# A change to a kernel

A Trainium2 kernel in Tile. Each change is traced through the code before it is run; then its result is given, and at the end why.

## The inputs

From the reference program:

~~~python
D_MODEL = 1024
BATCH = 1
SEQ = 512
DEPTH = 1
MEM_LEN = 256
CONV_W = D_MODEL
CONV_K = 3
SB_HEADS = 8
SB_HEAD_DIM = 128
SB_W = SB_HEADS * SB_HEAD_DIM
Q_BLOCK = 128
X_HEADS = 4
X_HEAD_DIM = D_MODEL // X_HEADS
D_FF = 2816
RMS_EPS = 1e-6
PROJ_SIZES = (CONV_W, CONV_W, CONV_W, SB_W, SB_W, SB_W, D_MODEL, D_MODEL)
kernel_name = 'hybrid_conv_stickbreak_macaron_layer'
_drawn_inputs = setup_inputs
def setup_inputs(seed: int = 0) -> dict:
    key = jax.random.key(seed)
    ks = jax.random.split(key, 21)
    f32 = jnp.float32
    def dense(k, shape):
        return jax.random.normal(k, shape, f32) * (shape[0] ** -0.5)
    def gain(k):
        return 1.0 + 0.01 * jax.random.normal(k, (D_MODEL,), f32)
    return {
        'x': jax.random.normal(ks[0], (BATCH, SEQ, D_MODEL), f32),
        'mem': jax.random.normal(ks[1], (BATCH, MEM_LEN, D_MODEL), f32),
        'g_ffn1': gain(ks[2]),
        'w_ffn1_gu': dense(ks[3], (D_MODEL, 2 * D_FF)),
        'w_ffn1_down': dense(ks[4], (D_FF, D_MODEL)),
        'g_mix': gain(ks[5]),
        'w_in': dense(ks[6], (D_MODEL, sum(PROJ_SIZES))),
        'b_gate': 0.01 * jax.random.normal(ks[7], (2 * D_MODEL,), f32),
        'conv_w': jax.random.normal(ks[8], (CONV_K, CONV_W), f32) * (CONV_K ** -0.5),
        'w_conv_out': dense(ks[9], (CONV_W, D_MODEL)),
        'w_attn_out': dense(ks[10], (SB_W, D_MODEL)),
        'w_o': dense(ks[11], (D_MODEL, D_MODEL)),
        'g_cross': gain(ks[12]),
        'g_mem': gain(ks[13]),
        'w_cq': dense(ks[14], (D_MODEL, D_MODEL)),
        'w_ckv': dense(ks[15], (D_MODEL, 2 * D_MODEL)),
        'w_co': dense(ks[16], (D_MODEL, D_MODEL)),
        'g_ffn2': gain(ks[17]),
        'w_ffn2_gu': dense(ks[18], (D_MODEL, 2 * D_FF)),
        'w_ffn2_down': dense(ks[19], (D_FF, D_MODEL)),
        'g_final': gain(ks[20]),
    }
def setup_inputs(seed=0):
    import zlib
    import numpy as np
    out = dict(_drawn_inputs(seed))
    spreads = {}
    factors = {'g_ffn1': 8.0,
     'g_mix': 6.147,
     'b_gate': 33.378,
     'g_cross': 64.0,
     'g_mem': 64.0,
     'g_ffn2': 64.0,
     'g_final': 34.837}
    for name, (base, spread) in spreads.items():
        noise = np.random.default_rng([zlib.crc32(name.encode()), seed]).standard_normal(out[name].shape)
        drawn = base * np.exp(spread * noise) if base else spread * noise
        out[name] = __import__('jax').numpy.asarray(drawn.astype(out[name].dtype))
    for name, factor in factors.items():
        out[name] = (out[name] * factor).astype(out[name].dtype)
    return out
~~~

## The kernel

This version passes the check below. Parts that the changes do not touch are left out, as marked.

~~~python
from contextlib import ExitStack, contextmanager
import concourse.bass as bass
import concourse.tile as tile
from concourse import mybir
from concourse._compat import with_exitstack
from concourse.masks import make_identity
F32 = mybir.dt.float32
F32R = mybir.dt.float32r
I32 = mybir.dt.int32
AF = mybir.ActivationFunctionType
ALU = mybir.AluOpType
AX = mybir.AxisListType
P = 128
S = 512
D = 1024
KC = D // P
M = 256
FF = 2816
FC = FF // P
HEADS = 8
XH = 4
EPS = 1e-6
G_FFN1, G_MIX, G_CROSS, G_MEM, G_FFN2 = (8 * i for i in range(5))
B_GC, B_GS = 40, 48
CW = 56
NCONST = 80
BLOCKS = tuple((n, min(512, FF - n)) for n in range(0, FF, 512))
def _pairs():
    out = []
    for n, w in BLOCKS:
        c, m = n // P, w // P // 2
        out += [(c + j, c + m + j) for j in range(m)]
    return out
PAIRS = _pairs()
UP = (1, 2, 5, 3, 6, 7, 4)
DOWN = (1, 5, 6, 3, 7, 2, 4)
BANK = {1: "A", 2: "B", 3: "C", 4: "A", 5: "C", 6: "A", 7: "A"}
OPENS = (1, 2, 5)
SIDE = (1, 2, 4, 7, 6, 5, 3)
WIDE = 1408
AHEAD = 2
UNITS_AHEAD, LOADS_AHEAD = 4, 5
@with_exitstack
def layer_kernel(ctx, tc, xt, xr, memt, consts, g_final, w_gu1, w_dn1, w_dt1, w_qk, w_v, w_cx, w_cb, w_gate,
                 w_mix, w_o, w_ck, w_cv, w_cq, w_co, w_gu2, w_dn2, w_dt2, out):
    nc = tc.nc
    cpool = ctx.enter_context(tc.tile_pool(name="cpool", bufs=1))
    spool = ctx.enter_context(tc.tile_pool(name="spool", bufs=4))
    psum = ctx.enter_context(tc.tile_pool(name="psum", bufs=8, space=bass.MemoryType.PSUM))
    dram = ctx.enter_context(tc.tile_pool(name="dram", bufs=1, space=bass.MemoryType.DRAM))
    kept = ctx.enter_context(tc.tile_pool(name="kept", bufs=1))
    KEPT = dict(x1=((P, 1024), 4), whi=((P, 1024), 3), wlo=((P, 1024), 3), E=((P, 4, S), 2), A=((P, S), 8),
                first=((P, 1024), 2))
    pools = {}
    def kept_tile(tag, dt=F32):
        shape, n = KEPT[tag]
        return kept.tile(list(shape), dt, tag=tag, name=nm(tag), bufs=n)
    @contextmanager
    def phase(**bufs):
        with ExitStack() as s:
            for name, n in bufs.items():
                pools[name] = s.enter_context(tc.tile_pool(name=nm(name), bufs=n, reuse_waits="tile"))
            yield
    names = {}
    def nm(base):
        names[base] = names.get(base, 0) + 1
        return f"{base}{names[base]}"
    def act_tile(dt=F32):
        return pools["a"].tile([P, S], dt, tag="a", name=nm("a"))
    def front():
        out = [(kept_tile("A", F32R), kept_tile("A", F32R)) for _ in range(4)]
        for _ in range(2):
            t = kept_tile("E", F32R)
            out += [(t[:, 0, :], t[:, 1, :]), (t[:, 2, :], t[:, 3, :])]
        return out
    def wide_tile(dt=F32):
        return pools["a"].tile([P, WIDE], dt, tag="Z", name=nm("w"), bufs=3)
    def bank(shape=(P, S)):
        return psum.tile(list(shape), F32, tag="ps", name=nm("ps"))
    def zbank():
        return psum.tile([P, S], F32, tag="ps", name=nm("z"))
    cst = cpool.tile([P, NCONST], F32, name="cst")
    def col(base, i):
        return cst[:, base + i:base + i + 1]
    ident = cpool.tile([P, P], F32, name="ident")
    ones = cpool.tile([P, P], F32, name="ones")
    nc.gpsimd.memset(ones, 1.0)
    scratch = spool.tile([P, 1], F32, tag="scratch", name="scratch", bufs=1)
# ... lines 89 to 94 left out
    def dma(out_, in_, queue="sync", **kw):
        engine = getattr(nc, queue)
        if queue in last:
            with tc.issue_after(last[queue].ins):
                last[queue] = engine.dma_start(out=out_, in_=in_, **kw)
        else:
            last[queue] = engine.dma_start(out=out_, in_=in_, **kw)
    def mul(out_, a, b):
        nc.vector.tensor_tensor(out=out_, in0=a, in1=b, op=ALU.mult)
    def split_hi(hi, src, scale=None):
        if scale is None:
            nc.scalar.activation(hi, src, AF.Copy)
        else:
            nc.scalar.activation(hi, src, AF.Copy, scale=scale)
    def split_lo(lo, src, hi, scale=None):
        if scale is None:
            nc.vector.tensor_tensor(out=lo, in0=src, in1=hi.bitcast(F32), op=ALU.subtract)
        else:
            nc.vector.scalar_tensor_tensor(out=lo, in0=src, scalar=scale, in1=hi.bitcast(F32),
                                           op0=ALU.mult, op1=ALU.subtract)
    def split(src, scale=None, room=None):
        hi, lo = room or (act_tile(F32R), act_tile(F32R))
        split_hi(hi, src, scale)
        split_lo(lo, src, hi, scale)
        return hi, lo
    def split_narrow(src, scale=None):
        t = act_tile(F32R)
        hi, lo = t[:, :M], t[:, M:]
        split_hi(hi, src, scale)
        split_lo(lo, src, hi, scale)
        return hi, lo
    def split_some(src, c):
        hi = act_tile(F32R)
        lo = act_tile(F32R)
        split_hi(hi[:, c], src[:, c])
        split_lo(lo[:, c], src[:, c], hi[:, c])
        return hi, lo
    def mm3(ps, wh, wl, xh, xl, first, last, **kw):
        nc.tensor.matmul(ps, wh, xh, start=first, stop=False, **kw)
        nc.tensor.matmul(ps, wh, xl, start=False, stop=False, **kw)
        nc.tensor.matmul(ps, wl, xh, start=False, stop=last, **kw)
    prog = []
    def step(fn, block=None, half=0, width=P):
        prog.append((fn, block, half, width))
# ... lines 139 to 145 left out
        def load():
            block = blocks[len(raws)]
            raws.append([])
            for half in range(2):
                raw = kept_tile("x1")
                dma(raw, block[:, half * 1024:(half + 1) * 1024])
                raws[-1].append(raw)
        def prepare(n):
            _, block, half, width = prog[n]
            at = next(i for i, b in enumerate(blocks) if b is block)
            while len(raws) < min(at + 2, len(blocks)):
                load()
            hi, lo = kept_tile("whi", F32R), kept_tile("wlo", F32R)
            src = raws[at][half]
            split_hi(hi, src)
            split_lo(lo, src, hi)
            parts[n] = tuple(t.rearrange("p (k c) -> p k c", c=width) for t in (hi, lo))
# ... lines 163 to 174 left out
    held = []
    def evacuate(fn):
        if held:
            held.append(fn)
        else:
            fn()
    def hold():
        held.append(None)
    def release():
        fns = held[1:]
        held.clear()
        for fn in fns:
            fn()
    def tile_step(block, half, xs, evac, n=S, k0=0, ktot=KC, box=None):
        box = {} if box is None else box
        def fn(hi, lo):
            nk = hi.shape[1]
            if k0 == 0:
                box["ps"] = bank((P, n))
            ps = box["ps"]
            for k in range(nk):
                mm3(ps, hi[:, k, :], lo[:, k, :], *xs[k0 + k], k0 + k == 0, k0 + k == ktot - 1)
            if k0 + nk == ktot:
                evacuate(lambda: evac(ps))
        step(fn, block, half)
# ... lines 200 to 216 left out
    class Norm:
        def __init__(self, n=S, room=act_tile):
            self.n, self.acc, self.room = n, None, room
        def square(self, h):
            sq = self.room()[:, :self.n]
            nc.scalar.activation(sq, h, AF.Square)
            return sq
        def add(self, h):
            sq = self.square(h)
            if self.acc is None:
                self.acc = sq
            else:
                nc.vector.tensor_tensor(out=self.acc, in0=self.acc, in1=sq, op=ALU.add)
        def reduce(self, last=None):
            nt = self.n // P
            ps = zbank()
            parts = [self.acc] if last is None else [self.acc, last]
            for part in parts:
                for t in range(nt):
                    nc.tensor.matmul(ps[:, t:t + 1], part[:, t * P:(t + 1) * P], ones[:, 0:1],
                                     start=part is self.acc and t == 0, stop=part is parts[-1],
                                     skip_group_check=True)
            self.newton(ps[:, :nt])
        def newton(self, sums):
            nt = self.n // P
            v = spool.tile([P, nt], F32, tag="nv", name=nm("nv"))
            nc.vector.tensor_scalar(out=v, in0=sums, scalar1=1.0 / D, scalar2=EPS, op0=ALU.mult, op1=ALU.add)
            yi = spool.tile([P, nt], I32, tag="nyi", name=nm("nyi"))
            nc.vector.tensor_scalar(out=yi, in0=v.bitcast(I32), scalar1=1, scalar2=None,
                                    op0=ALU.logical_shift_right)
            y0 = spool.tile([P, nt], I32, tag="ny0", name=nm("ny0"))
            nc.vector.tensor_scalar(out=y0, in0=yi, scalar1=-1.0, scalar2=float(0x5F3759DF),
                                    op0=ALU.mult, op1=ALU.add)
            y = y0.bitcast(F32)
            for _ in range(3):
                a = spool.tile([P, nt], F32, tag="na", name=nm("na"))
                nc.vector.scalar_tensor_tensor(out=a, in0=y, scalar=-0.5, in1=y, op0=ALU.mult, op1=ALU.mult)
                b = spool.tile([P, nt], F32, tag="nb", name=nm("nb"))
                nc.vector.tensor_tensor(out=b, in0=a, in1=v, op=ALU.mult)
                y2 = spool.tile([P, nt], F32, tag="ny", name=nm("ny"), bufs=8)
                nc.vector.scalar_tensor_tensor(out=y2, in0=b, scalar=1.5, in1=y, op0=ALU.add, op1=ALU.mult)
                y = y2
            self.cols = y
        def diagonal(self):
            self.dg = act_tile(F32R), act_tile(F32R)
            for t in range(self.n // P):
                hi, lo = (d[:, t * P:(t + 1) * P] for d in self.dg)
                y = self.cols[:, t:t + 1]
                nc.vector.tensor_scalar(out=hi, in0=ident, scalar1=y, scalar2=None, op0=ALU.mult)
                nc.vector.scalar_tensor_tensor(out=lo, in0=ident, scalar=y, in1=hi.bitcast(F32),
                                               op0=ALU.mult, op1=ALU.subtract)
        def spread(self, copy=None):
            ps = zbank()[:, :self.n]
            for i, d in enumerate(self.dg):
                nc.tensor.matmul(ps, ones_r, d[:, :self.n], start=i == 0, stop=i == 1)
            self.row = act_tile()[:, :self.n]
            if copy is None:
                nc.vector.tensor_copy(out=self.row, in_=ps)
            else:
                copy(self.row, ps)
        def spread_and_release(self):
            self.diagonal()
            self.spread()
            release()
    class Unit:
        def __init__(self, fn, need=-1):
            self.fn, self.need, self.parts = fn, need, None
    class Plan:
        def __init__(self):
            self.steps, self.units, self.loads, self.loaded = [], [], [], 0
            self.behind = ()
        def step(self, fn):
            self.steps.append((fn, None))
        def load(self, fn):
            self.loads.append(fn)
            return len(self.loads) - 1
        def unit(self, fn, need):
            self.units.append(Unit(fn, need))
            return self.units[-1]
        def start_loads(self, upto):
            while self.loaded < min(upto, len(self.loads)):
                self.loads[self.loaded]()
                self.loaded += 1
        def run(self):
            made = 0
            place = {id(u): n for n, u in enumerate(self.units)}
            for fn, last in self.steps:
                if last is not None:
                    while made < min(place[id(last)] + 1 + UNITS_AHEAD, len(self.units)):
                        x = self.units[made]
                        self.start_loads(x.need + 1 + (LOADS_AHEAD if x.need > 3 else 2) if x.need >= 0 else 0)
                        x.parts = x.fn()
                        made += 1
                fn()
    class Weights:
        STARTS = {"x1": 0, "x2": 3, "x3": 2}
        def __init__(self, plan, tiles, n, chain, tags):
            self.plan, self.src, self.n, self.t, self.at, self.chain, self.tags = plan, tiles, n, {}, {}, chain, tags
            self.size = [q[0].shape[-1] for q in tiles]
        def load(self, x, u):
            def fn():
                t = weight_tile(self.tags[x] + ("b" if u >= 4 and x != "x2" else ""))[:, :self.size[u]]
                dma(t, self.src[u][self.STARTS[x]], "gpsimd" if place in self.plan.behind else "sync")
                self.t[x, u] = t
            place = self.at[x, u] = self.plan.load(fn)
        EARLY = {1: ("x1", 1), 2: ("x2", None), 5: ("x1", "x3", "x1"), 3: ("x3", 1), 6: ("x1", "x1", "x2"),
                 7: ("x3", None), 4: ("x2", None)}
        LATE = {**EARLY, 2: ("x2", "x2", "x1"), 6: ("x1", None), 4: ("x1", None)}
        DMA_ONLY = {**EARLY, 5: ("x1", 2), 6: ("x1", 3), 4: ("x1", None)}
        def unit(self, i, u):
            tiles = [x for x in self.chain[i] if isinstance(x, str)]
            return self.plan.unit(lambda: self.make(i, u), max(self.at[x, u] for x in tiles))
        def make(self, i, u):
            x, *then = self.chain[i]
            x = self.t[x, u]
            parity["n"] += 1
            hi, lo = (weight_tile(tag + ("" if parity["n"] % 5 < 3 else "b"), F32R) for tag in ("whi", "wlo"))
            m = self.size[u]
            split_hi(hi[:, :m], x)
            split_lo(lo[:, :m], x, hi[:, :m])
            if len(then) == 2:
                src, dst = (self.t[k, u] for k in then)
                nc.vector.tensor_tensor(out=dst, in0=dst, in1=src, op=ALU.add)
            elif then[0] is not None:
                dma(x, self.src[u][then[0]], "gpsimd", accum_op=ALU.add)
            return [(hi[:, j:j + self.n], lo[:, j:j + self.n]) for j in range(0, m, self.n)]
    def mm_strassen(ps, sides, units, first, last, **kw):
        parts = [x for u in units for x in u.parts]
        for k, ((ah, al), (bh, bl)) in enumerate(zip(sides, parts)):
            nc.tensor.matmul(ps, ah, bh, start=first and k == 0, stop=False, **kw)
            nc.tensor.matmul(ps, ah, bl, start=False, stop=False, **kw)
            nc.tensor.matmul(ps, al, bh, start=False, stop=last and k == len(parts) - 1, **kw)
    xbufs = dict(x1b=2, x2=3, x3=4, x3b=2, whib=2, wlob=2)
    parity = {"n": 0}
    def weight_tile(tag, dt=F32):
        if tag in KEPT:
            return kept_tile(tag, dt)
        return pools["w"].tile([P, 1024], dt, tag=tag, name=nm(tag), bufs=xbufs[tag])
    def side_tile(dt=F32R):
        return pools["s"].tile([P, 1024], dt, tag="side", name=nm("s"))
    def up(g, r, w_gu, begin, source, norm):
        plan, parts = Plan(), {}
        plan.behind = (4, 5, 6, 7)
        spilled = dram.tile([P, 7, len(PAIRS), 256], F32, name=nm("spilled"))
        def half(t):
            return t.rearrange("p (k c) -> p k c", c=256)
        box = {}
        def operands():
            x = [kept_tile("E") for _ in range(2)]
            box["s3"], box["s4"] = x[0][:, :, 256:], x[1][:, :, :256]
            for k in range(2):
                src = source[:, 4 * k:4 * k + 4, :] if source is not None else x[k]
                box["a11" if k == 0 else "a12"], box["a21" if k == 0 else "a22"] = src[:, :, :256], src[:, :, 256:]
            return x
        def sum_(key, out_, x, g0, y, op):
            box[key] = out_
            for k in range(4):
                nc.vector.scalar_tensor_tensor(out=out_[:, k], in0=box[x][:, k], scalar=col(g, g0 + k), in1=y[:, k],
                                               op0=ALU.mult, op1=op)
        def make_side(i):
            if i == 5:
                t = half(side_tile(F32))
                for k in range(4):
                    nc.scalar.activation(t[:, k], box["a21"][:, k], AF.Copy, scale=col(g, k))
                sum_("v", half(side_tile(F32)), "a22", 4, t, ALU.subtract)
            elif i == 3:
                sum_("w", half(side_tile(F32)), "a11", 0, box["v"], ALU.add)
                sum_("s4", box["s4"], "a12", 4, box["w"], ALU.subtract)
                nc.gpsimd.tensor_tensor(out=box["s3"], in0=box["a11"], in1=box["a21"], op=ALU.subtract)
            src, gains = {1: ("a11", 0), 2: ("a12", 4), 5: ("v", None), 3: ("s4", None), 6: ("w", None),
                          7: ("s3", 0), 4: ("a22", 4)}[i]
            src = box[src]
            hi, lo = (kept_tile("first", F32R), kept_tile("first", F32R)) if i == 1 else (side_tile(), side_tile())
            parts[i] = hi, lo
            if gains is None:
                sign = -1.0 if i in (3, 6) else None
                split_hi(half(hi), src, sign)
                split_lo(half(lo), src, half(hi), sign)
            else:
                for k in range(4):
                    gain = col(g, gains + k)
                    split_hi(half(hi)[:, k], src[:, k], gain)
                    split_lo(half(lo)[:, k], src[:, k], half(hi)[:, k], gain)
            if i == 3:
                norm()
        def evac_of(n):
            a = {}
            def copy(key, ps, scale=1.0, func=AF.Copy):
                a[key] = kept_tile("A")[:, :n]
                nc.scalar.activation(a[key], ps, func, scale=scale)
            def add(key, ps, op):
                nc.vector.tensor_tensor(out=a[key], in0=a[key], in1=ps, op=op)
            def gate(t):
                nc.vector.scalar_tensor_tensor(out=a["g", t], in0=a["g", t], scalar=r.cols[:, t:t + 1],
                                               in1=a.pop(("u", t)), op0=ALU.mult, op1=ALU.mult)
            def evac(i, t, ps):
                t2 = t + 2
                if i == 1:
                    copy(("g", t), ps)
                elif i == 2:
                    add(("g", t), ps, ALU.add)
                    nc.scalar.activation(a["g", t], a["g", t], AF.Silu, scale=r.cols[:, t:t + 1])
                elif i == 5:
                    copy(("u", t2), ps, -1.0)
                elif i == 3:
                    copy(("u", t), ps, -1.0)
                elif i == 6:
                    add(("u", t), ps, ALU.subtract)
                    gate(t)
                elif i == 7:
                    add(("u", t2), ps, ALU.subtract)
                elif i == 4:
                    copy(("g", t2), ps, r.cols[:, t2:t2 + 1], AF.Silu)
                    gate(t2)
            return a, evac
        def turn(a, j, m, place):
            e = kept_tile("E").rearrange("p k (a c) -> p (k a) c", c=256)
            for c, (chunk, order) in enumerate(((j, (2, 3, 0, 1)), (j + m, (0, 1, 2, 3)))):
                ps = bank()
                for n, t in enumerate(order):
                    nc.tensor.transpose(out=ps[:, n * P:(n + 1) * P], in_=a["g", t][:, chunk * P:(chunk + 1) * P],
                                        identity=ident)
                nc.scalar.activation(e[:, 2 * c:2 * c + 2, :].rearrange("p k c -> p (k c)"), ps, AF.Copy)
            nc.vector.tensor_tensor(out=e[:, 4:7:2, :], in0=e[:, 1:4:2, :],
                                    in1=e[:, 0:1, :].to_broadcast([P, 2, 256]), op=ALU.subtract)
            nc.vector.tensor_tensor(out=e[:, 5, :], in0=e[:, 6, :], in1=e[:, 1, :], op=ALU.add)
            nc.vector.tensor_tensor(out=e[:, 7, :], in0=e[:, 5, :], in1=e[:, 2, :], op=ALU.subtract)
            nc.gpsimd.dma_start(out=spilled[:, :, place, :], in_=e[:, 1:, :])
        place, late, row = 0, None, 0
        for b, (_, n) in enumerate(BLOCKS):
            per = 1024 // n
            units = 4 // per
            w = Weights(plan, [[w_gu[row + q * units + u] for q in range(4)] for u in range(units)], n,
                        Weights.EARLY if b else Weights.DMA_ONLY,
                        dict(x1="x2" if b == 1 else "x1", x2="x2" if b > 1 else "x1", x3="x3"))
            row += 4 * units
            for x in w.STARTS:
                for u in range(units):
                    w.load(x, u)
            a, evac = evac_of(n)
            turns = dict(zip((1, 2), late)) if late is not None else {}
            if b == 0:
                plan.step(lambda: begin(plan, operands()))
            banks = {}
            def product(i, us, t, banks, n, evac):
                opens, name = i in OPENS, (BANK[i], t)
                if opens:
                    banks[name] = bank((P, n))
                ps = banks[name]
                sides = [tuple(x[:, k * 256 + t * P:k * 256 + (t + 1) * P] for x in parts[i]) for k in range(4)]
                mm_strassen(ps, sides, us, opens, True, skip_group_check=not opens)
                evac(i, t, ps)
            for p, i in enumerate(UP):
                if p in turns:
                    plan.step(turns[p])
                if b == 0:
                    plan.unit(lambda i=i: make_side(i), -1)
                us = [w.unit(i, u) for u in range(units)]
                for t in range(2):
                    plan.steps.append((lambda i=i, us=us, t=t, banks=banks, n=n, evac=evac:
                                       product(i, us, t, banks, n, evac), us[-1]))
            m = n // P // 2
            late = [lambda a=a, j=j, m=m, p=place + j: turn(a, j, m, p) for j in range(m)]
            place += m
        for job in late:
            plan.step(job)
        plan.run()
        return spilled
    def down(spilled, res, w_dn, w_dt, before, done, between={}):
        plan, n = Plan(), len(PAIRS)
        tiles = [[w_dn[q * (n // 2) + u] for q in range(4)] for u in range(n // 2)] + [[w_dt[q] for q in range(4)]]
        w = Weights(plan, tiles, 512, Weights.LATE, dict(x1="x3", x2="x2", x3="x1"))
        banks = {}
        def side(i, a, m):
            box = {}
            def load():
                box["raw"] = side_tile(F32)[:, :m * 256]
                dma(box["raw"], spilled[:, SIDE.index(i), a:a + m, :].rearrange("p n c -> p (n c)"))
            def make():
                sign = -1.0 if i == 6 else None
                hi, lo = (side_tile(F32R)[:, :m * 256] for _ in range(2))
                split_hi(hi, box["raw"], sign)
                split_lo(lo, box["raw"], hi, sign)
                return hi, lo
            return plan.unit(make, plan.load(load))
        def evac(i, t, ps):
            t2 = t + 2
            tok, half, f = {1: (t, 0, 0.5), 2: (t, 0, 0.5), 5: (t2, 1, -0.5), 3: (t, 1, -0.5), 6: (t, 1, -0.5),
                            7: (t2, 1, -0.5), 4: (t2, 0, 0.5)}[i]
            o = res(tok, half)
            nc.vector.scalar_tensor_tensor(out=o, in0=ps.rearrange("p (m c) -> p m c", c=P), scalar=f, in1=o,
                                           op0=ALU.mult, op1=ALU.add)
            done(i, t)
        def product(i, sd, us, a, m, t):
            opens, name = i in OPENS, (BANK[i], t)
            if opens and a == 0:
                banks[name] = bank()
            ps = banks[name]
            sides = [tuple(x[:, k * 256 + t * P:k * 256 + (t + 1) * P] for x in sd.parts) for k in range(m)]
            mm_strassen(ps, sides, us, opens and a == 0, a + m == n, skip_group_check=not opens)
            if a + m == n:
                evac(i, t, ps)
        cuts = list(range(0, n, 4))
        order = [(i, a) for i in DOWN[:2] for a in cuts[:-1]] + [(i, cuts[-1]) for i in DOWN[:2]]
        order += [(i, a) for i in DOWN[2:] for a in cuts]
        for place, (i, a) in enumerate(order):
            if place == 0:
                plan.step(before)
            m = min(a + 4, n) - a
            parts = range(a // 2, (a + m + 1) // 2)
            for x, first in (("x1", 1), ("x3", 5), ("x2", 2)):
                if i == first:
                    for u in parts:
                        w.load(x, u)
            sd = side(i, a, m)
            us = [w.unit(i, u) for u in parts]
            for t in range(2):
                plan.steps.append((lambda i=i, sd=sd, us=us, a=a, m=m, t=t: product(i, sd, us, a, m, t), us[-1]))
            if (i, a) in between:
                plan.step(between[i, a])
        plan.run()
    h_all = cpool.tile([P, KC, S // P, P], F32, name="h")
    h = [h_all[:, k].rearrange("p t c -> p (t c)") for k in range(KC)]
    def residual(tok, half):
        return h_all[:, 4 * half:4 * half + 4, tok, :]
    r1, rm = Norm(), Norm()
    xm, room = [None] * KC, []
    def load_x(plan, x):
        def quarter(k, s_):
            dma(x[k][:, :, s_:s_ + 256], xt[4 * k:4 * k + 4, :, s_:s_ + 256].rearrange("k p s -> p k s"))
        dma(cst, consts)
        quarter(0, 0)
        plan.start_loads(2)
        quarter(1, 0)
        plan.start_loads(4)
        quarter(0, 256)
        quarter(1, 256)
    def squares_of(tok, half, sums):
        sq = side_tile(F32)[:, :S]
        nc.scalar.activation(sq.rearrange("p (k c) -> p k c", c=P), residual(tok, half), AF.Square,
                             accum_out=sums[:, 4 * half + tok:4 * half + tok + 1])
    def add_halves(sums, n=4):
        both = spool.tile([P, n], F32, tag="both", name=nm("both"))
        nc.vector.tensor_tensor(out=both, in0=sums[:, :n], in1=sums[:, 4:4 + n], op=ALU.add)
        return both
    def norm1():
        dma(h_all, xr, "gpsimd")
        sums = spool.tile([P, 8], F32, tag="sums1", name="sums0", bufs=2)
        for tok in range(4):
            for half in range(2):
                squares_of(tok, half, sums)
        r1.newton(add_halves(sums))
    turned = {}
    def turn_tokens(ms, ts):
        for m in ms:
            if m not in turned:
                turned[m] = bank()
        for t in ts:
            for m in ms:
                nc.tensor.transpose(out=turned[m][:, t * P:(t + 1) * P], in_=h_all[:, m, t, :], identity=ident)
    def split_turned(ms):
        for m in ms:
            ps = turned.pop(m)
            xm[m] = split(ps, col(G_MIX, m), room[(m + 4) % KC])
            nc.scalar.activation(h[m], ps, AF.Copy)
    with phase(s=12, w=1):
        spilled = up(G_FFN1, r1, w_gu1, load_x, None, norm1)
        sums = spool.tile([P, 8], F32, tag="sums1", name="sums1", bufs=2)
        def squares(i, t):
            part = {2: (t, 0), 3: (t, 1), 7: (t + 2, 1), 4: (t + 2, 0)}.get(i)
            if part is not None:
                squares_of(*part, sums)
        def upper():
            room.extend(front())
            for m in range(4, KC):
                turn_tokens([m], range(4))
                split_turned([m])
        down(spilled, residual, w_dn1, w_dt1, lambda: None, squares,
             {(2, 8): upper, (4, 4): lambda: turn_tokens(range(4), (0, 1))})
        rm.newton(add_halves(sums))
    mixer_pools = phase(a=43, c=1)
    mixer_pools.__enter__()
    fence = pools["c"].tile([P, S], F32, name="fence")
    ceil = pools["c"].tile([P, S], F32, name="ceil")
    ones_r = pools["c"].tile([P, P], F32R, name="ones_r")
    negones = pools["c"].tile([P, P], F32R, name="negones")
    negtri = pools["c"].tile([P, P], F32R, name="negtri")
    nc.vector.tensor_scalar(out=ones_r, in0=ones, scalar1=1.0, scalar2=None, op0=ALU.mult)
    def late_constants():
        nc.gpsimd.memset(fence, 1.0)
        nc.gpsimd.affine_select(out=fence[:, :P], in_=fence[:, :P], pattern=[[1, P]], compare_op=ALU.is_gt,
                                fill=0.0, base=0, channel_multiplier=-1)
        nc.gpsimd.affine_select(out=fence[:, 2 * P:], in_=fence[:, 2 * P:], pattern=[[1, 2 * P]],
                                compare_op=ALU.is_gt, fill=0.0, base=-P, channel_multiplier=-1)
        tri = act_tile()[:, :P]
        nc.gpsimd.affine_select(out=tri, in_=ones, pattern=[[-1, P]], compare_op=ALU.is_ge, fill=0.0,
                                base=0, channel_multiplier=1)
        nc.vector.tensor_scalar(out=negones, in0=ones, scalar1=-1.0, scalar2=None, op0=ALU.mult)
        nc.vector.tensor_scalar(out=negtri, in0=tri, scalar1=-1.0, scalar2=None, op0=ALU.mult)
        nc.vector.tensor_scalar(out=ceil, in0=fence, scalar1=1.0e4, scalar2=-1.0e4, op0=ALU.mult, op1=ALU.add)
    row2 = act_tile()
    qk = {}
    def ev_q(hd, ps):
        f = act_tile()
        nc.vector.scalar_tensor_tensor(out=f, in0=ps, scalar=float(P) ** -0.5, in1=rm.row,
                                       op0=ALU.mult, op1=ALU.mult)
        qk["q", hd] = split(f)
    def ev_k(hd, ps):
        f = act_tile()
        mul(f, ps, rm.row)
        qk["k", hd] = split(f)
    qk_blocks = [w_qk[hd] for hd in range(HEADS)]
    def q_step(hd):
        tile_step(qk_blocks[hd], 0, xm, lambda ps: ev_q(hd, ps))
    def k_step(hd):
        tile_step(qk_blocks[hd], 1, xm, lambda ps: ev_k(hd, ps))
    vs = {}
    def values(half):
        def ev(t, ps):
            vs[half, t] = split(ps, rm.cols[:, t:t + 1])
        rows_steps(w_v[half], xm, 4, ev)
    places = {0: (0, slice(0, S), slice(0, S)), 1: (1, slice(P, S), slice(P, S)),
              2: (2, slice(0, 256), slice(256, S)), 3: (2, slice(256, S), slice(256, S))}
    spans = {0: slice(0, S), 1: slice(P, S), 2: slice(0, S)}
    starts = {0: 0, 1: S, 2: 896}
    regions = {0: slice(0, S), 1: slice(S, 896), 2: slice(896, WIDE)}
    fenced = {0: P, 1: P, 2: S}
    zs, sps, ys, yc = {}, {}, [], []
    def scores(hd):
        qh, ql = qk.pop(("q", hd))
        kh, kl = qk.pop(("k", hd))
        z = zs[hd] = {b: zbank() for b in (2, 1, 0)}
        for j in (3, 2, 1, 0):
            b, c, cq = places[j]
            ck = slice(j * P, (j + 1) * P)
            mm3(z[b][:, c], kh[:, ck], kl[:, ck], qh[:, cq], ql[:, cq], j != 2, True, skip_group_check=j == 2)
        t = wide_tile()
        for b in (2, 1, 0):
            nc.scalar.activation(t[:, regions[b]], z[b][:, spans[b]], AF.Abs)
        nc.scalar.activation(t, t, AF.Exp, scale=-1.0)
        nc.scalar.activation(t, t, AF.Ln, bias=1.0)
        for b in (2, 1, 0):
            tb = t[:, regions[b]]
            nc.vector.scalar_tensor_tensor(out=tb, in0=z[b][:, spans[b]], scalar=0.0, in1=tb,
                                           op0=ALU.max, op1=ALU.add)
            f = fenced[b]
            mul(tb[:, :f], tb[:, :f], fence[:, :f])
        hi, lo = wide_tile(F32R), wide_tile(F32R)
        split_hi(hi, t)
        split_lo(lo, t, hi)
        later = act_tile()
        nc.vector.tensor_tensor(out=later[:, 256:], in0=t[:, 896:1152], in1=t[:, 1152:], op=ALU.add)
        after1 = split_some(later, slice(256, S))
        nc.vector.tensor_tensor(out=later[:, 256:], in0=later[:, 256:], in1=t[:, 640:896], op=ALU.add)
        nc.vector.tensor_copy(out=later[:, P:256], in_=t[:, S:640])
        after0 = split_some(later, slice(P, S))
        sps[hd] = t, (hi, lo), (after0, after1)
    av = {}
    def sticks(hd):
        z = zs.pop(hd)
        t, sp, after = sps.pop(hd)
        for b in (2, 1, 0):
            if b == 2:
                sums = [(slice(256, S), negtri, sp, slice(1152, WIDE)), (slice(0, 256), negones, sp, slice(1152, WIDE)),
                        (slice(0, 256), negtri, sp, slice(896, 1152))]
            else:
                c = slice((b + 1) * P, S)
                sums = [(c, negones, after[b], c), (spans[b], negtri, sp, regions[b])]
            for co, lhs, src, ci in sums:
                for part in range(2):
                    nc.tensor.matmul(z[b][:, co], lhs, src[part][:, ci], start=False,
                                     stop=part == 1 and lhs is negtri, skip_group_check=True)
            f = slice(spans[b].start, spans[b].start + fenced[b])
            nc.vector.tensor_tensor(out=z[b][:, f], in0=z[b][:, f], in1=ceil[:, :fenced[b]], op=ALU.min)
# ... lines 691 to 711 left out
    def ev_cc(ps):
        cv["t"] = act_tile()
        mul(cv["t"], ps, row2)
    def ev_cx(c, ps):
        p = cv["t"]
        mul(p, ps, p)
        s = act_tile()
        nc.vector.tensor_scalar(out=s, in0=p, scalar1=col(CW, 16 + c), scalar2=None, op0=ALU.mult)
        nc.vector.scalar_tensor_tensor(out=s[:, 1:], in0=p[:, :S - 1], scalar=col(CW, 8 + c), in1=s[:, 1:],
                                       op0=ALU.mult, op1=ALU.add)
        nc.vector.scalar_tensor_tensor(out=s[:, 2:], in0=p[:, :S - 2], scalar=col(CW, c), in1=s[:, 2:],
                                       op0=ALU.mult, op1=ALU.add)
        mul(s, s, rm.row)
        cv["s"] = s
    def ev_cb(late, ps):
        s = cv["s"]
        mul(s, ps, s)
        yc.append(s if late else split(s))
    gates = {}
    def ev_gate(m, j, ps, sig=True):
        t = act_tile()
        mul(t, ps, rm.row)
        gates[m, j] = t
        if sig:
            sigmoid(m, j)
    def sigmoid(m, j):
        nc.scalar.activation(gates[m, j], gates[m, j], AF.Sigmoid, bias=col((B_GC, B_GS)[j], m))
    gate_blocks = [w_gate[m] for m in range(KC)]
    def gate_step(m, j, sig=True):
        tile_step(gate_blocks[m], j, xm, lambda ps: ev_gate(m, j, ps, sig))
    LATE = 5
    step(hold)
    first = {}
    def first_part(j, ks, hi=None, lo=None):
        if hi is not None:
            first[j] = bank(), hi, lo
        ps, hi, lo = first[j]
        for k in ks:
            mm3(ps, hi[:, k, :], lo[:, k, :], *xm[k], k == 4, k == 3)
        if ks[0] == 0:
            evacuate(lambda: (ev_q, ev_k)[j](0, ps))
    step(lambda: turn_tokens(range(4), (2,)))
    step(lambda hi, lo: first_part(0, range(4, KC), hi, lo), qk_blocks[0], 0)
    def lower():
        turn_tokens(range(4), (3,))
        split_turned(range(4))
# ... lines 758 to 784 left out
    def split_late(i):
        for lst in (ys, yc):
            t = kept_tile("first", F32R) if i == 0 else None
            lst[i] = split(lst[i], room=None if t is None else (t[:, :S], t[:, S:]))
    for m in range(1, KC):
        gate_step(m, 0)
# ... lines 791 to 794 left out
    def ev_conv_out(m, ps):
        mul(gates[m, 0], gates[m, 0], ps)
    def ev_attn_out(m, ps):
        g, f = gates.pop((m, 1)), gates.pop((m, 0))
        mul(g, g, ps)
        nc.vector.tensor_tensor(out=f, in0=f, in1=g, op=ALU.add)
        mg.append(split(f))
# ... lines 802 to 806 left out
    def after_mixer(m, ps):
        nc.vector.tensor_tensor(out=h[m], in0=ps, in1=h[m], op=ALU.add)
        if not xc:
            room[:] = front()
        xc.append(split(h[m], col(G_CROSS, m), room[m]))
        rc.add(h[m])
    mx, rmem = [], Norm(M)
    def load_mem():
        for half in range(2):
            t = kept_tile("x1").rearrange("p (k c) -> p k c", c=M)
            dma(t, memt[:, half * 1024:(half + 1) * 1024].rearrange("p (k c) -> p k c", c=M))
            mx.append(t)
    def split_mem():
        raw = list(mx)
        mx.clear()
        for k in range(KC):
            t = raw[k // 4][:, k % 4, :]
            mx.append(split_narrow(t, col(G_MEM, k)))
            rmem.add(t)
# ... lines 826 to 838 left out
    def scales():
        rc.reduce()
        for name, f in (("pos", float(M) ** -0.5), ("neg", -float(M) ** -0.5)):
            scl[name] = spool.tile([P, 4], F32, tag=name, name=name, bufs=1)
            nc.vector.tensor_scalar(out=scl[name], in0=rc.cols, scalar1=f, scalar2=None, op0=ALU.mult)
    def ev_ck(ps):
        f = act_tile()[:, :M]
        mul(f, ps, rmem.row)
        kts.append(split_narrow(f))
# ... lines 848 to 856 left out
    def ev_cq(c, ps):
        cq[c] = split(ps)
    cq_blocks = [w_cq[u] for u in range(XH)]
    def cq_steps(hd):
        for j in range(2):
            tile_step(cq_blocks[hd], j, xc, lambda ps, c=2 * hd + j: ev_cq(c, ps))
    def softmax(hd):
        for two in range(2):
            sc = zbank()
            for i in range(2):
                t = 2 * two + i
                tc_ = slice(t * P, (t + 1) * P)
                for c in range(2):
                    qh, ql = cq[2 * hd + c]
                    mm3(sc[:, i * M:(i + 1) * M], qh[:, tc_], ql[:, tc_], *kts[2 * hd + c], c == 0, c == 1)
            mxt = spool.tile([P, 2], F32, tag="mxt", name=nm("mxt"))
            nc.vector.reduce_max(out=mxt, in_=sc.rearrange("p (i m) -> p i m", m=M), axis=AX.X)
            nb = spool.tile([P, 2], F32, tag="nb1", name=nm("nb1"))
            mul(nb, mxt, scl["neg"][:, 2 * two:2 * two + 2])
            e = act_tile()
            sm = spool.tile([P, 2], F32, tag="sm", name=nm("sm"))
            for i in range(2):
                nc.scalar.activation(e[:, i * M:(i + 1) * M], sc[:, i * M:(i + 1) * M], AF.Exp, bias=nb[:, i:i + 1],
                                     scale=scl["pos"][:, 2 * two + i:2 * two + i + 1], accum_out=sm[:, i:i + 1])
            rec = spool.tile([P, 2], F32, tag="rec", name=nm("rec"))
            nc.vector.reciprocal(out=rec, in_=sm)
            for i in range(2):
                half = e[:, i * M:(i + 1) * M]
                nc.vector.tensor_scalar(out=half, in0=half, scalar1=rec[:, i:i + 1], scalar2=None, op0=ALU.mult)
                es[hd, 2 * two + i] = half
    def turn(hd):
        pt = [bank(), bank()]
        for t in range(4):
            for mc in range(2):
                nc.tensor.transpose(out=pt[mc][:, t * P:(t + 1) * P], in_=es[hd, t][:, mc * P:(mc + 1) * P],
                                    identity=ident)
        pts[hd] = [split(ps) for ps in pt]
    def mix(hd):
        for c in range(2):
            po = bank()
            dcol = hd * 2 + c
            vc = slice((dcol % 4) * P, (dcol % 4 + 1) * P)
            for mc in range(2):
                vh, vl = vm[dcol // 4, mc]
                mm3(po, vh[:, vc], vl[:, vc], *pts[hd][mc], mc == 0, mc == 1)
            os_[dcol] = split(po)
    def cross_values(half):
        def ev(t, ps):
            vm[half, t] = split(ps, rmem.cols[:, t:t + 1])
        rows_steps(w_cv[half], mx, 2, ev)
    cq_steps(0)
    cq_steps(1)
    step(lambda: softmax(0))
    cross_values(0)
    step(lambda: turn(0))
    step(lambda: softmax(1))
    cq_steps(2)
    step(lambda: mix(0))
    step(lambda: turn(1))
    step(lambda: softmax(2))
    cq_steps(3)
    step(lambda: mix(1))
    step(lambda: turn(2))
    step(lambda: softmax(3))
    cross_values(1)
    step(lambda: turn(3))
    step(lambda: mix(2))
    step(lambda: mix(3))
    rf = Norm(room=lambda: kept_tile("A"))
    def after_cross(m, ps):
        nc.vector.tensor_tensor(out=h[m], in0=ps, in1=h[m], op=ALU.add)
        rf.add(h[m])
    for i in range(KC // 2):
        block = w_co[i]
        for j in range(2):
            tile_step(block, j, os_, lambda ps, m=2 * i + j: after_cross(m, ps))
    run()
    mixer_pools.__exit__(None, None, None)
    with phase(s=12, w=1):
        spilled = up(G_FFN2, rf, w_gu2, lambda plan, x: None, h_all.rearrange("p k t c -> p k (t c)"), rf.reduce)
        gain = kept_tile("E").rearrange("p k c -> p (k c)")[:, :D]
        nc.sync.dma_start(out=gain, in_=g_final.partition_broadcast(P))
        sums2 = spool.tile([P, 8], F32, name="sums2", bufs=1)
        def turn_back():
            for m in range(KC):
                ps = bank()
                for t in range(4):
                    nc.tensor.transpose(out=ps[:, t * P:(t + 1) * P], in_=h[m][:, t * P:(t + 1) * P],
                                        identity=ident)
                nc.scalar.activation(h[m], ps, AF.Copy)
        def squares2(i, t):
            part = {2: (t, 0), 3: (t, 1), 7: (t + 2, 1), 4: (t + 2, 0)}.get(i)
            if part is not None:
                squares_of(*part, sums2)
            if i in (2, 4):
                finish(part[0])
        def finish(tok):
            ro = Norm(P)
            both = spool.tile([P, 1], F32, tag="both", name=nm("both"))
            nc.vector.tensor_tensor(out=both, in0=sums2[:, tok:tok + 1], in1=sums2[:, 4 + tok:5 + tok], op=ALU.add)
            ro.newton(both)
            for half in (1, 0):
                c = slice(half * 512, (half + 1) * 512)
                o, gh = residual(tok, half), gain[:, c].rearrange("p (k c) -> p k c", c=P)
                if half:
                    mul(o, o, gh)
                    nc.scalar.activation(o, o, AF.Copy, scale=ro.cols)
                else:
                    nc.vector.scalar_tensor_tensor(out=o, in0=o, scalar=ro.cols, in1=gh, op0=ALU.mult,
                                                   op1=ALU.mult)
                nc.sync.dma_start(out=out[tok][:, c].rearrange("p (k c) -> p k c", c=P), in_=o)
        down(spilled, residual, w_dn2, w_dt2, turn_back, squares2)
def _tiles(w):
    import numpy as np
    k, n = w.shape
    return np.ascontiguousarray(
        w.reshape(k // P, P, n // 256, 2, P).transpose(2, 1, 3, 0, 4).reshape(n // 256, P, -1))
def _paired(a, b):
    import numpy as np
    k, n = a.shape
    both = np.stack([w.reshape(k // P, P, n // P, P).transpose(2, 1, 0, 3) for w in (a, b)], axis=2)
    return np.ascontiguousarray(both.reshape(n // P, P, -1))
def _quads(w, k1, k2, n1, n2, two):
    import numpy as np
    out = []
    for ks, (n, m) in ((k1, n1), (k1, n2), (k2, n2), (k2, n1)):
        q = np.stack([w[c * P:(c + 1) * P, n:n + m] for c in ks])
        out.append(q.reshape(len(ks) // two, two, P, m).transpose(0, 2, 1, 3).reshape(-1, P, two * m))
    return np.concatenate(out)
def _up(w):
    import numpy as np
    k1, k2 = range(KC // 2), range(KC // 2, KC)
    return np.concatenate([_quads(w, k1, k2, (n, m), (FF + n, m), 1024 // m) for n, m in BLOCKS])
def _down(w):
    k1, k2 = ([p[i] for p in PAIRS] for i in range(2))
    even = len(PAIRS) // 2 * 2
    return (_quads(w, k1[:even], k2[:even], (0, 512), (512, 512), 2),
            _quads(w, k1[even:], k2[even:], (0, 512), (512, 512), 1))
def _halves(w):
    import numpy as np
    n = w.shape[1] // 512
    return np.ascontiguousarray(w.reshape(2, 4, P, n, 512).transpose(3, 0, 2, 1, 4).reshape(n, 2, P, 2048))
def kernel(**inputs):
    import numpy as np
    import concourse.bacc as bacc
    from concourse.bass_utils import run_bass_kernel_spmd
    i = {k: np.asarray(v) for k, v in inputs.items()}
    cb, cc, cx, q, k, v, gc, gs = (i["w_in"][:, D * n:D * (n + 1)] for n in range(8))
    def chan(a):
        return a.reshape(-1, P).T
    consts = np.concatenate(
        [chan(i[n]) for n in ("g_ffn1", "g_mix", "g_cross", "g_mem", "g_ffn2", "b_gate")]
        + [chan(i["conv_w"])], axis=1)
    dn1, dt1 = _down(i["w_ffn1_down"])
    dn2, dt2 = _down(i["w_ffn2_down"])
    arrays = {
        "xt": i["x"][0].T.reshape(KC, P, S),
        "xr": i["x"][0].reshape(S // P, P, KC, P).transpose(1, 2, 0, 3),
        "memt": i["mem"][0].T.reshape(KC, P, M).transpose(1, 0, 2).reshape(P, KC * M),
        "consts": consts,
        "g_final": i["g_final"].reshape(1, D),
        "w_gu1": _up(i["w_ffn1_gu"]),
        "w_dn1": dn1,
        "w_dt1": dt1,
        "w_qk": _paired(q, k),
        "w_v": _halves(v),
        "w_cx": _paired(cc, cx),
        "w_cb": _tiles(cb),
        "w_gate": _paired(gc, gs),
        "w_mix": _paired(i["w_conv_out"], i["w_attn_out"]),
        "w_o": _tiles(i["w_o"]),
        "w_ck": _tiles(i["w_ckv"][:, :D]),
        "w_cv": _halves(i["w_ckv"][:, D:]),
        "w_cq": _tiles(i["w_cq"]),
        "w_co": _tiles(i["w_co"]),
        "w_gu2": _up(i["w_ffn2_gu"]),
        "w_dn2": dn2,
        "w_dt2": dt2,
    }
    nc = bacc.Bacc("TRN2", target_bir_lowering=False, num_devices=1)
    feed, args = {}, []
    for name, a in arrays.items():
        a = np.ascontiguousarray(a)
        feed[f"in_{name}"] = a
        args.append(nc.dram_tensor(f"in_{name}", a.shape, mybir.dt.from_np(a.dtype), kind="ExternalInput").ap())
    args.append(nc.dram_tensor("out_t", (S // P, P, D), F32, kind="ExternalOutput").ap())
# ... lines 1043 to 1047 left out
~~~

## The check

Each version is built for the chip and then run in the instruction-level simulator with its race detector on. The run must end, and the outputs must be finite and agree with the reference within bounds. A version can fail by a data race, a semaphore race, a deadlock, NaN or inf, wrong values, a read of memory that it has not written, or a refusal by the build. The simulator fills memory that was never written with NaN and refuses most reads of bytes that still belong to an earlier tile. Tile gives a tile its slot at its first write; tiles of one tag take their slots in the order in which the code first writes them, while other ready work may be reordered; a deadlock over slots is found when the kernel is built.

## Change 1, to the kernel above

~~~diff
--- before.py
+++ after.py
@@ -397,7 +397,7 @@
                     gain = col(g, gains + k)
                     split_hi(half(hi)[:, k], src[:, k], gain)
                     split_lo(half(lo)[:, k], src[:, k], half(hi)[:, k], gain)
-            if i == 3:
+            if i == 4:
                 norm()
         def evac_of(n):
             a = {}
@@ -415,13 +415,13 @@
                     copy(("g", t), ps)
                 elif i == 2:
                     add(("g", t), ps, ALU.add)
-                    nc.scalar.activation(a["g", t], a["g", t], AF.Silu, scale=r.cols[:, t:t + 1])
                 elif i == 5:
                     copy(("u", t2), ps, -1.0)
                 elif i == 3:
                     copy(("u", t), ps, -1.0)
                 elif i == 6:
                     add(("u", t), ps, ALU.subtract)
+                    nc.scalar.activation(a["g", t], a["g", t], AF.Silu, scale=r.cols[:, t:t + 1])
                     gate(t)
                 elif i == 7:
                     add(("u", t2), ps, ALU.subtract)
~~~

### Trace

1. The hunks, in order.
 - `make_side`: `norm()` now runs at the end of `make_side(4)`, not `make_side(3)`. This touches `r.cols`, spool tiles, "side" tiles in the first layer half, one "ps" bank and the accumulator of tag "A" in the last.
 - `evac` at i == 2 loses the Silu on `a["g", t]`.
 - `evac` at i == 6 gains that Silu between the subtraction into `a["u", t]` and `gate(t)`.

2. Is `r.cols` set in Python before `evac(6)` names it? Block 0 has n = 512, so per = 2 and units = 2. Each product adds one side unit and two weight units: side at 3p, weights at 3p+1 and 3p+2. With `UP = (1, 2, 5, 3, 6, 7, 4)`, side 4 (p = 6) is unit 18. A step of product p makes units while `made < place + 1 + UNITS_AHEAD`, which is 3p+7.
 - p = 0: units 0..6.
 - p = 3: units 0..15, so no norm yet.
 - p = 4 (product 6): units 0..18, and unit 18 is `make_side(4)`.

 The norm is therefore called before `fn()` of product 6, t = 0, with no unit to spare.

3. Does any read of `r.cols` come earlier than p = 4? The evacuations of 1, 5 and 3 use copies with scale 1.0 or -1.0, and 2 is now only an add. `gate(t)` at 6, the scale at 4 and `gate(t2)` follow. Later blocks come after. No early read remains.

4. Is the value unchanged? `a["g", t]` holds product 1 plus product 2 from `add(("g", t), ps, ALU.add)`. Products 5 and 3 touch only "u" keys. At 6 the Silu precedes `gate(t)`, which multiplies the same g by `r.cols` and u. `turn` reads g in the next block, at p = 1 and 2 there, or, for the last block, after the loop. The Silu is the same ScalarE instruction on the same SBUF operands, and Tile tracks the in-place dependency from VectorE's add through Silu to VectorE's gate. Same arithmetic.

5. Can the first half's norm starve on "side" slots (s=12)? First writes in order: 2 hi, lo; t; v; 5 hi, lo; w; 3 hi, lo; 6 hi, lo; 7 hi, lo; 4 hi, lo, which is 15, then eight squares. The 13th to 15th need releases of t or of product 2's pair, and neither needs the norm now. When the squares come, sides 6, 7 and 4 hold six slots; the rest are released by products 2, 5 and 3 or by side preparation. Even a strict rotation, putting the squares on tiles 4..11, waits at most for product 6's matmuls reading 6 hi and lo. Those matmuls need bank A after evacuation 1, not `r.cols`. No cycle.

6. `dma(h_all, xr, "gpsimd")` now queues behind accumulating weight DMAs of units up to 17. Could one of those wait on the norm? Weight unit 12 (product 7, u = 1) reuses a whi or whib slot five units back, unit 7, which belongs to product 5 or 3. Those products need only evacuations 1, 2 and 5, which are norm-free. In `DMA_ONLY`, 7 is `("x3", None)` and starts nothing. The queue drains; `h_all` has no earlier reader in this half.

7. In the last half `rf.reduce` reads `self.acc`, one of eight "A" tiles, and it now lives longer. Before the norm, block 0 first-writes g0, g1, u2, u3, u0, u1: six tiles. With acc that makes seven of eight. g2 and g3 come at product 4, after reduce has released acc. If g0 were nevertheless given acc's slot, reduce's matmuls need only acc, `ones` and a bank, so they can be scheduled ahead. It fits.

8. Does `zbank()` find a bank? At p = 4, `OPENS` has opened A, B and C for t = 0, 1: six of eight. The sums bank is a seventh, with its own `start` flag. As the Trainium skill's PSUM page states, `first_mm` clears bits only in the bank it writes, so the A banks, to which products 6, 7 and 4 still add, keep theirs. Clear.

9. Does the later norm meet changed data? `rf.acc` was finished in `after_cross`; `h_all` is read by the sides and not written in `up` except by norm1's DMA. Spool tag "ny" has 8 buffers and `newton` makes three per call; no other newton runs inside `up`. The left-out lines of `run` and the gather do not enter here.

10. Weighing: no fault was found. The riskiest new access is the `r.cols` read in `evac(6)` at block 0, t = 0, closed by `while made < min(place[id(last)] + 1 + UNITS_AHEAD, ...)`, which reaches unit 18 exactly. The forecast is a pass.

Verdict before the run: it passes the check (chance of passing: 90 in 100).

### Result

The version deadlocked.

~~~text
DeadlockException: Deadlock detected!
Tile s17_371 (needed by I-372, InstActivation from kernel.py::556) is waiting for a slot of tag 'side' of pool 's1' (bufs=12); all of that tag's slots are held by s10_218, s11_269, s12_270, s13_313, s14_314, s15_359, s16_360, s2_131, s3_132, s6_163, s7_164, s9_217.
Tile x24_533 (needed by I-534, InstDMACopy from kernel.py::99) is waiting for a slot of tag 'x2' of pool 'w1' (bufs=3); all of that tag's slots are held by x21_249, x22_251, x23_497.
Tile whib9_649 (needed by I-651, InstActivation from kernel.py::106) is waiting for a slot of tag 'whib' of pool 'w1' (bufs=2); all of that tag's slots are held by whib7_499, whib8_535.
Tile whi14_599 (needed by I-601, InstActivation from kernel.py::106) is waiting for a slot of tag 'whi' of pool 'kept' (bufs=3); all of that tag's slots are held by whi11_493, whi12_542, whi13_594.
If the tiles on a line above must be live at the same time, raise bufs= for their tag or give some of them another tag.
  line 1043, in kernel: with tile.TileContext(nc) as tc:
~~~

## Trying a fix

The first line is the fault. Pool `s1` takes the name s1, so s2, s3 are product 2's hi and lo; s6, s7 product 5's; s9, s10, s11, s12, s13, s14, s15, s16 those of 3, 6, 7 and 4. s17 is the first square. Step 5 counts the pairs as freed by their products, but `product` reads `parts[i]` in every block, so all twelve stay live. With `if i == 4` the squares start after the last pair; the later blocks' turns need gated values, those need `r.cols`, and `r.cols` needs the squares: a cycle. The x24, whib9 and whi14 lines concern later weights held up behind it. The repair must give `norm1` scratch outside "side". "E" serves: both operand tiles are free once the sides are made, and the next "E" is in `turn`. `rf.reduce` takes no side tile.

~~~diff
--- before.py
+++ after.py
@@ -552,6 +552,7 @@
         quarter(0, 256)
         quarter(1, 256)
-    def squares_of(tok, half, sums):
-        sq = side_tile(F32)[:, :S]
+    def squares_of(tok, half, sums, sq=None):
+        if sq is None:
+            sq = side_tile(F32)[:, :S]
         nc.scalar.activation(sq.rearrange("p (k c) -> p k c", c=P), residual(tok, half), AF.Square,
                              accum_out=sums[:, 4 * half + tok:4 * half + tok + 1])
@@ -563,7 +564,8 @@
         dma(h_all, xr, "gpsimd")
         sums = spool.tile([P, 8], F32, tag="sums1", name="sums0", bufs=2)
+        squares = kept_tile("E")
         for tok in range(4):
             for half in range(2):
-                squares_of(tok, half, sums)
+                squares_of(tok, half, sums, squares[:, tok, :])
         r1.newton(add_halves(sums))
     turned = {}
~~~

Twelve lasting side tiles now fit twelve slots, since t, v and w are released. The third "E" tile waits only for side preparation, which never needs the norm, and later turns wait for its eight squares. No SBUF is added; both halves of a token overwrite one unread strip on ScalarE. The risks are a hidden wait of the `h_all` DMA behind the weight DMAs, and the longer life of `rf.acc`, counted at seven of eight "A" tiles. Chance of passing: 85 in 100.

The patched version passed the check.

The run confirms that the eight squares get their scratch from tag "E" and that the "A" count holds; the patched version was not run on a chip. The patch cures the fault for the check and keeps the whole change. It holds one of the two "E" slots until the squares end, and a token's second square follows its first. No `turn` tile waits longer for that slot: `turn` transposes gated values, which need `r.cols` and so all eight squares already. The try's "must give" is too strong: a thirteenth "side" slot, if SBUF has room for it, would also let the squares run, one after another. The code shows no other place to mend.

## Why change 1 failed

The rule comes from the message and from Tile's slots: a tile that needs a slot waits for a release, and here no release could come without the norm. Block 0 has six "A" tiles live when product 4 is evacuated, and the next first write of that tag, `a["g", t2]`, is scaled by `r.cols`. Every "A" tile of the later blocks comes after it, so their products cannot be evacuated, and the last of them is what frees a side pair. Before the change, `norm1` at `i == 3` found seven "side" tiles live, w included, and five free; the pairs of sides 6, 7 and 4 came after the squares.

On a chip. The build stops while the instructions are being ordered, so no program exists and nothing reaches a chip.

The trace in hindsight. Step 5 went wrong. It counted the fifteen first writes correctly, then went on with "the rest are released by products 2, 5 and 3 or by side preparation". Only t, v and w go that way: 15 − 3 = 12 stay. The trace took block 0's product as a side's last reader. The dictionary in `plan, parts = Plan(), {}` is made once per `up`, `plan.unit(lambda i=i: make_side(i), -1)` stands under `if b == 0`, and `product` builds `sides` from `parts[i]` for all six blocks. That shows the tag full before the first square.

Its "No cycle" rested on side 6 being freed by product 6 of block 0, which is false for the same reason. Step 10's pass followed from it. Step 6 is loose as well: the twelfth weight unit reuses the whi slot of the seventh, which is product 3's, not "5 or 3". Steps 2 and 3 hold, but the order of Python calls does not show that the scratch has a slot. Step 7's count of "A" tiles fits the patched version, which passed.

To carry over. When a call that takes scratch from a shared tag moves later, count the tiles live there by their last reader across every later block of the loop, not by the first product that reads them. Then check whether any release depends on the moved call's own result.
